# A change to a kernel

A Trainium2 kernel in raw Bass. Each change is traced through the code before it is run; then its result is given, and at the end why.

## The inputs

From the reference program:

~~~python
D_MODEL = 2048
BATCH = 1
SEQ = 256
DEPTH = 2
MEM_LEN = 256
EPS = 1e-6
ROPE_THETA = 10000.0
POOL_WINDOWS = (2, 4, 8, 16)
POOL_GROUPS = len(POOL_WINDOWS)
POOL_GC = D_MODEL // POOL_GROUPS
N_HEADS = 16
HEAD_DIM = D_MODEL // N_HEADS
IDX_HEADS = 16
IDX_DIM = 64
TOPK_MAX = 256
Q_BLOCK = 128
X_HEADS = 4
X_HEAD_DIM = 128
FFN_HIDDEN = ((8 * D_MODEL + 3 * 256 - 1) // (3 * 256)) * 256
ATTN_SPLITS = (N_HEADS * HEAD_DIM, HEAD_DIM, HEAD_DIM, IDX_HEADS * IDX_DIM, IDX_DIM, IDX_HEADS)
ATTN_IN = sum(ATTN_SPLITS)
N_POOL_LAYERS = (DEPTH + 1) // 2
N_ATTN_LAYERS = DEPTH // 2
HEAD_DIM_2 = 64
HALF_DIM = HEAD_DIM_2 // 2
N_MIXERS = 4
N_HEADS_PER_MIXER = 8
MIX_WIDTH = N_MIXERS * N_HEADS_PER_MIXER * HEAD_DIM_2
IN_COLS = 4 * MIX_WIDTH + N_HEADS_PER_MIXER
N_QK_NORMED = 3
RMS_EPS = 1e-6
DILATED_SEGMENTS = ((128, 1), (512, 4), (2048, 16))
MOBA_BLOCK = 256
MOBA_TOPK = 3
MOBA_Q_CHUNK = 64
NEG = -1e30
SCALE = HEAD_DIM_2 ** -0.5
_drawn_inputs = setup_inputs
def setup_inputs(seed=0):
    out = dict(first_inputs(seed))
    for name, value in second_inputs(seed + 1).items():
        if name != "x":
            out[name + "_2"] = value
    return out
def setup_inputs(seed=0):
    import zlib
    import numpy as np
    out = dict(_drawn_inputs(seed))
    spreads = {}
    factors = {'norm_xattn': 7.207,
     'norm_memory': 5.672,
     'norm_gain_2': 4.979,
     'q_norm_gain_2': 8.0,
     'k_norm_gain_2': 8.0}
    for name, (base, spread) in spreads.items():
        noise = np.random.default_rng([zlib.crc32(name.encode()), seed]).standard_normal(out[name].shape)
        drawn = base * np.exp(spread * noise) if base else spread * noise
        out[name] = jnp.asarray(drawn.astype(out[name].dtype))
    for name, factor in factors.items():
        out[name] = (out[name] * factor).astype(out[name].dtype)
    return out
~~~

## The kernel

This version passes the check below. Parts that the changes do not touch are left out, as marked.

~~~python
import numpy as np
import concourse.bass as bass
from concourse import mybir
from concourse.alu_op_type import AluOpType as ALU
from contextlib import ExitStack
F32 = mybir.dt.float32
F32R = mybir.dt.float32r
I32 = mybir.dt.int32
ACT = mybir.ActivationFunctionType
AX = mybir.AxisListType
P = 128
SEQ = 256
# ... lines 13 to 21 left out
CB = 512
# ... lines 23 to 37 left out
def program(nc, a):
    ctx = ExitStack()
    with ctx:
# ... lines 41 to 45 left out
        top = [base]
        def at(name, shape, off, dt=F32):
            return nc.alloc_sbuf_tensor_at(name, [P] + list(shape), dt, offset=off)
        def new(name, shape, dt=F32):
            off = top[0]
            top[0] += (4 * int(np.prod(shape)) + 31) // 32 * 32
            assert top[0] <= base + slab_bytes, (name, top[0] - base - slab_bytes)
            return at(name, shape, off, dt)
        x = new("x", [TB, D])
        actT_hi = new("actT_hi", [KT, SEQ], F32R)
        actT_lo = new("actT_lo", [KT, SEQ], F32R)
        w_raw = new("w_raw", [NS, UK * CB])
        w_hi = new("w_hi", [NS, UK * CB], F32R)
        w_lo = new("w_lo", [NS, UK * CB], F32R)
        SG = top[0]
        sg = new("sg", [TB, CB])
        hid = new("hid", [TB, CB])
        U = top[0]
        top[0] += 2 * HKT * SEQ * 4
        hidT_hi = at("hidT_hi", [HKT, SEQ], U, F32R)
        hidT_lo = at("hidT_lo", [HKT, SEQ], U + HKT * SEQ * 4, F32R)
        xn = at("xn", [TB, D], U)
        band = at("band", [4, 2, SEQ], U + 16384)
        pscale = at("pscale", [D], U + 65536)
        mem_s = at("mem_s", [TB, D], U + 49152)
        xkv = at("xkv", [TB, 1024], U + 45056)
        xkv1 = at("xkv1", [TB, 1024], U + 53248)
        xq = at("xq", [TB, 512], U + 24576)
        fgain = at("fgain", [D], U + 45056)
        ain = at("ain", [TB, ATTN_IN], U)
        def proj(r, m):
            return pall[:, 4 * r + m]
        kT = at("kT", [SEQ], U + 28672)
        kiT = at("kiT", [SEQ], U + 29696)
        selmask = at("selmask", [TB, SEQ], U + 30720)
        pall = at("pall", [16, TB, CB], U)
        yT_hi = at("yT_hi", [KT, SEQ], U + 16384, F32R)
        yT_lo = at("yT_lo", [KT, SEQ], U + 32768, F32R)
        SCR = U + 65536
        S2 = at("S2", [2, 4, SEQ], SCR)
        S3 = at("S3", [4, SEQ], SG + 4096)
        def S(n):
            return S3[:] if n % 3 == 2 else S2[:, n % 3]
        PT = at("PT", [2, 4, 2, P], SCR + 8192)
        qkT = at("qkT", [2, 4, SEQ], SCR + 16384)
        tmpA = at("tmpA", [2048], SCR)
        tmpB = at("tmpB", [2048], SCR + 8192)
# ... lines 93 to 103 stand in the diff
        gcols = new("gcols", [len(GAINS), KT])
        hgain = new("hgain", [2, 2, 3, 64])
        fbias = new("fbias", [2, TB, 8])
        pos = new("pos", [TB], I32)
        posf = new("posf", [TB])
        TABLES = top[0]
        sinT = new("sinT", [TB, 96])
        cosT = new("cosT", [TB, 96])
        ss = new("ss", [96])
        nv = new("nv", [96])
        rr = new("rr", [96])
        rt = new("rt", [96])
        rmem = new("rmem", [TB])
        rx = new("rx", [TB])
        fing = new("fing", [KT])
        nmx = new("nmx", [3, 4])
        sums = new("sums", [4, 4])
        rsum = new("rsum", [2, 4])
        wf = at("wf", [KT * 8], TABLES)
        wf_both = at("wf_both", [KT, 16], TABLES + KT * 8 * 4, F32R)
        fx = new("fx", [TB, 8])
        fl = new("fl", [TB, 8])
        lf = at("lf", [TB, 104], SG + 4096)
        sel = new("sel", [8], F32R)
        wis = at("wis", [TB, 16], SG + 1024)
        mx8 = new("mx8", [8])
        ncum = at("ncum", [SEQ], SG, F32R)
        fT = at("fT", [SEQ], SG + 2048)
        ang = at("ang", [TB, 96], U + 61440)
        rnd = at("rnd", [TB, 96], U + 62464)
        turnA = at("turnA", [256], SG + 1024)
        turnB = at("turnB", [256], SG + 3072)
        ropeA = at("ropeA", [1024], U + 32768)
        ropeB = at("ropeB", [1024], U + 36864)
        kidup = at("kidup", [TB, P], SCR)
        ixr = at("ixr", [2, 4, SEQ], SCR + 2048)
        isc = at("isc", [TB, SEQ], SCR + 10240)
        isw = at("isw", [SEQ], SCR + 12288)
        zero = at("zero", [SEQ], SCR + 13312)
        ps = ctx.enter_context(nc.psum_tensor("ps", [P, 8, 512], F32))
# ... lines 144 to 203 left out
        st_sp = sem("st_sp")
# ... lines 205 to 211 left out
        def add(name, wview, kts, pairs, cols, per_pair=2, width=CB):
# ... lines 213 to 223 left out
        add("kv0", wv(a["xattn_w_kv"][0]), [full] * 2, 1, two)
        add("pool", a["pool_w"].rearrange("l g (k p) n -> p (l g k) n", p=P), [four] * 4, 1, lambda i: (0,) * 4, 4)
        def add_xattn_ffn(l):
            add(f"xq{l}", wv(a["xattn_w_q"][l]), [full], 1, lambda i: (0,), 1)
            if l == 0:
                add("kv1", wv(a["xattn_w_kv"][1]), [full] * 2, 1, two)
            add(f"xo{l}", wv(a["xattn_w_o"][l]), [four] * 2, 2, two)
            add(f"fin{l}", wv(a["ffn_w_in"][l]), [full] * 2, HID // CB, lambda i: (i * CB, HID + i * CB))
            add(f"fout{l}", wv(a["ffn_w_out"][l]), [list(range(HKT))] * 2, 2, two)
        add_xattn_ffn(0)
        add("akv", wv(a["attn_w_in"][0]), [full] * 2, 1, lambda i: (4 * CB, 5 * CB))
        add("akv_end", wv(a["attn_w_in"][0]), [full], 1, lambda i: (6 * CB,), 1, ATTN_IN - 6 * CB)
        add("aq0", wv(a["attn_w_in"][0]), [full] * 2, 1, lambda i: (0, CB))
        add("aq1", wv(a["attn_w_in"][0]), [full] * 2, 1, lambda i: (2 * CB, 3 * CB))
        add("aout", wv(a["attn_w_out"][0]), [full] * 2, 2, two)
        add_xattn_ffn(1)
        for l in range(2):
            add(f"qk{l}", wv(a["w_in_2"][l]), [full] * 2, 2, lambda i: (2 * i * CB, (2 * i + 4) * CB))
            add(f"rest{l}", wv(a["w_in_2"][l]), [full] * NREST, 1, lambda i: tuple(c * CB for c in REST), NREST)
            add(f"out{l}", wv(a["w_out_2"][l]), [full] * 2, 2, two)
# ... lines 244 to 306 left out
        def dve_split(dve, us, i=0, body=0, first=False):
# ... lines 308 to 311 left out
            nc.vector.tensor_tensor(w_lo[:, v % NS], w_raw[:, v % NS], w_hi[:, v % NS].bitcast(F32),
                                    ALU.subtract).then_inc(w_lo_done, 1)
# ... lines 314 to 333 left out
        def pe_linear(pe, name, hi, lo, ready, ready0, k_off=0, mid=None, turned=None, unroll=False, rows=0):
            li = L[name]
            def body(i):
                for b in range(li.per_pair):
# ... lines 338 to 341 left out
                    for j in range(li.units):
# ... lines 343 to 348 left out
                        for kk in range(UK):
                            c = kk * li.width
                            for tb in range(TB):
                                if rows and i == 0 and b == 0 and j == 0 and kk == 0:
                                    pe.wait_ge(row_free[tb], rows)
                                for part, lhs in enumerate((hi, lo)):
                                    nc.tensor.matmul(
                                        ps[:, 2 * half + tb, 0:li.width], lhs[:, ks[kk], tb * P:(tb + 1) * P],
                                        w_hi[:, s, c:c + li.width],
                                        start=(j == 0 and kk == 0 and part == 0), stop=False)
                        pe.wait_ge(w_lo_done, us + 1 + i * li.body)
                        for kk in range(UK):
                            c = kk * li.width
                            for tb in range(TB):
                                mm = nc.tensor.matmul(
                                    ps[:, 2 * half + tb, 0:li.width], hi[:, ks[kk], tb * P:(tb + 1) * P],
                                    w_lo[:, s, c:c + li.width],
                                    start=False, stop=(j == li.units - 1 and kk == UK - 1))
                        mm.then_inc(w_used, 1)
# ... lines 368 to 373 left out
        def pe_rows(pe, name, hi, lo, k_off=0, ready=None, ready0=None, mid=None):
            li = L[name]
            def low(tb, j, s):
                for kk in range(UK):
                    k = UK * j + kk
                    mm = nc.tensor.matmul(ps[:, tb], hi[:, k + k_off, tb * P:(tb + 1) * P],
                                          w_lo[:, s, kk * CB:(kk + 1) * CB], start=False, stop=(k == KT - 1))
                return mm
            for e in range(li.per_pair):
                for j in range(li.units):
# ... lines 384 to 391 left out
                    for tb in range(TB):
# ... lines 393 to 396 left out
                        for kk in range(UK):
                            k = UK * j + kk
                            for part, lhs in enumerate((hi, lo)):
                                nc.tensor.matmul(ps[:, tb], lhs[:, k + k_off, tb * P:(tb + 1) * P],
                                                 w_hi[:, s, kk * CB:(kk + 1) * CB],
                                                 start=(k == 0 and part == 0), stop=False)
                        if not whole:
                            mm = low(tb, j, s)
                            if tb == 0:
                                mm.then_inc(row0_used, 1)
                    if whole:
                        pe.wait_ge(w_lo_done, us + 1)
                        for tb in range(TB):
                            mm = low(tb, j, s)
                    mm.then_inc(w_used, 1)
# ... lines 412 to 448 left out
        def vmark(ins):
            dve_n[0] += 1
            ins.then_inc(dve_step, 1)
        def vlink(ins):
            dve_n[0] += 1
            ins.then_inc(dve_step, 1)
            nc.vector.wait_ge(dve_step, dve_n[0])
# ... lines 456 to 478 left out
        def rstd(w, out=None):
            out = rr[:, 0:w] if out is None else out
            vlink(nc.vector.reciprocal(rr[:, 0:w], rt[:, 0:w]))
            vlink(nc.vector.tensor_tensor(rt[:, 0:w], rr[:, 0:w], rr[:, 0:w], ALU.mult))
            vlink(nc.vector.tensor_tensor(rt[:, 0:w], rt[:, 0:w], nv[:, 0:w], ALU.mult))
            vlink(nc.vector.tensor_scalar(rt[:, 0:w], rt[:, 0:w], -0.5, 1.5, ALU.mult, ALU.add))
            vlink(nc.vector.tensor_tensor(out, rr[:, 0:w], rt[:, 0:w], ALU.mult))
# ... lines 486 to 488 left out
        def dve_norm_steps(dve, name):
            n = NORMS.index(name)
            def variance():
                dve.wait_ge(sq_done, TB * (n + 1))
                nc.vector.tensor_scalar(nv[:, 0:TB], ss[:, 0:TB], 1.0 / D, EPS, ALU.mult, ALU.add).then_inc(var_done, 1)
# ... lines 494 to 496 left out
            def scales():
# ... lines 498 to 508 left out
                if name == "in0":
                    rstd(TB)
                    vlink(nc.vector.tensor_tensor(rx[:], rx[:], rr[:, 0:TB], ALU.mult))
# ... lines 512 to 521 left out
        RSTD = {n_: k + 1 for k, n_ in enumerate(n_ for n_ in NORMS if n_ not in ("mix0", "final"))}
# ... lines 523 to 541 left out
        def pe_turn(pe, name, src, ready, count, pool=False, part=None):
# ... lines 543 to 546 left out
            for c in range(*(part or (chunks,))):
# ... lines 548 to 551 left out
                for kk in range(2):
                    k = 2 * c + kk
                    if pool:
# ... lines 555 to 562 left out
                        mm = nc.tensor.matmul(out[:, o:o + P], src[:, 0, k * P:(k + 1) * P], band[:, g, 0, 0:P],
                                              start=True, stop=True)
                    else:
                        for h in range(TB):
# ... lines 567 to 569 left out
                            mm = nc.tensor.transpose(ps[:, 4 + c % 4, o:o + P], tile, ident[:])
                mm.then_inc(t_done, 1)
        def act_turn(act, name, gain=None, hi=None, k_off=0, part=None):
            t0, chunks = TS[name]
            hi = actT_hi if hi is None else hi
            if gain:
                act.wait_ge(gcols_in, 16)
            for c in range(*(part or (chunks,))):
                act.wait_ge(t_done, t0 + c + 1)
                k = 2 * c + k_off
                if gain is None:
                    nc.scalar.activation(hi[:, k:k + 2], ps[:, 4 + c % 4].rearrange("p (k t) -> p k t", k=2),
# ... lines 582 to 584 left out
                for kk in range(2):
                    ins = nc.scalar.activation(hi[:, k + kk], ps[:, 4 + c % 4, kk * SEQ:(kk + 1) * SEQ], ACT.Copy,
                                               scale=gcols[:, g, 2 * c + kk:2 * c + kk + 1])
                ins.then_inc(t_hi_done, 1)
        def dve_turn(dve, name, gain=None, hi=None, lo=None, k_off=0, part=None):
            t0, chunks = TS[name]
            hi, lo = (actT_hi, actT_lo) if hi is None else (hi, lo)
            for c in range(*(part or (chunks,))):
                dve.wait_ge(t_hi_done, t0 + c + 1)
                k = 2 * c + k_off
                if gain is None:
                    nc.vector.tensor_tensor(lo[:, k:k + 2], ps[:, 4 + c % 4].rearrange("p (k t) -> p k t", k=2),
                                            hi[:, k:k + 2].bitcast(F32), ALU.subtract).then_inc(t_lo_done, 1)
                    continue
                g = GAINS.index(gain)
                for kk in range(2):
                    ins = nc.vector.scalar_tensor_tensor(
                        out=lo[:, k + kk], in0=ps[:, 4 + c % 4, kk * SEQ:(kk + 1) * SEQ],
                        scalar=gcols[:, g, 2 * c + kk:2 * c + kk + 1],
                        in1=hi[:, k + kk].bitcast(F32), op0=ALU.mult, op1=ALU.subtract)
# ... lines 605 to 607 left out
        def pe_turn_x(pe, name, turned, i, b):
# ... lines 609 to 617 left out
            for c in range(2):
                for kk in range(2):
                    for h in range(TB):
                        o = kk * SEQ + h * P
                        k = 2 * c + kk
                        mm = nc.tensor.transpose(ps[:, 4 + 2 * p + c, o:o + P], stg[p][:, h, k * P:(k + 1) * P], ident[:])
                mm.then_inc(t_done, 1)
# ... lines 625 to 643 left out
        def dve_turn_x(dve, name, turned, i, b):
            t0 = TS[turned][0]
            e = block_no(name, i, b)
            for c in range(2):
                dve.wait_ge(t_hi_done, t0 + 2 * e + c + 1)
                for kk in range(2):
                    k = 2 * c + kk
                    hi, lo = x_home(turned, 4 * e + k)
                    ins = nc.vector.scalar_tensor_tensor(
                        out=lo, in0=ps[:, 4 + 2 * (b % 2) + c, kk * SEQ:(kk + 1) * SEQ], scalar=gain_of(turned, e, k),
                        in1=hi.bitcast(F32),
                        op0=ALU.mult, op1=ALU.subtract)
# ... lines 656 to 677 left out
        def dve_add_out(dve, name, turned):
            li = L[name]
            pool = name == "pool"
            def evac(i, b, used):
# ... lines 682 to 689 left out
                if pool:
                    sc = pscale[:, c0:c0 + CB].rearrange("p (o n) -> p o n", o=1).broadcast_to([P, TB, CB])
                    vlink(nc.vector.tensor_tensor(stg[b % 2][:], acc(b % 2), sc, ALU.mult))
                    nc.vector.tensor_tensor(stg[b % 2][:], xb, stg[b % 2][:], ALU.add).then_inc(stg_done, 1)
                else:
                    nc.vector.tensor_tensor(stg[b % 2][:], xb, acc(b % 2), ALU.add).then_inc(stg_done, 1)
# ... lines 696 to 709 left out
        def dve_last(dve, name):
            li = L[name]
            def evac(i, b, used):
                dve.wait_ge(w_used, used)
                xb = x[:, :, bass.ds(li.cols(i)[b], CB)]
                nc.vector.tensor_tensor(xb, xb, acc(b % 2), ALU.add).then_inc(acc_free[b % 2], 1)
# ... lines 716 to 722 left out
        def pe_ffn(pe, l):
            li = L[f"fin{l}"]
            h0 = NH * l
            def transposes(i):
                pe.wait_ge(hid_done, h0 + i)
                for j in range(4):
                    for h in range(TB):
                        mm = nc.tensor.transpose(ps[:, 4 + j // 2, (j % 2) * SEQ + h * P:(j % 2) * SEQ + (h + 1) * P],
                                                 hid[:, h, j * P:(j + 1) * P], ident[:])
                mm.then_inc(ht_done, 1)
            def body(i, first):
                for b in range(2):
# ... lines 735 to 744 left out
                    for j in range(li.units):
# ... lines 746 to 750 left out
                        for kk in range(UK):
                            k = UK * j + kk
                            for tb in range(TB):
                                for part, lhs in enumerate((actT_hi, actT_lo)):
                                    nc.tensor.matmul(
                                        ps[:, 2 * b + tb], lhs[:, k, tb * P:(tb + 1) * P],
                                        w_hi[:, s, kk * CB:(kk + 1) * CB], start=(k == 0 and part == 0), stop=False)
                        pe.wait_ge(w_lo_done, us + 1 + i * li.body)
                        for kk in range(UK):
                            k = UK * j + kk
                            for tb in range(TB):
                                mm = nc.tensor.matmul(
                                    ps[:, 2 * b + tb], actT_hi[:, k, tb * P:(tb + 1) * P],
                                    w_lo[:, s, kk * CB:(kk + 1) * CB], start=False, stop=(k == KT - 1))
                        mm.then_inc(w_used, 1)
# ... lines 766 to 802 left out
        def dve_ffn(dve, l):
            li = L[f"fin{l}"]
            h0 = NH * l
            def lo_part(i):
                dve.wait_ge(ht_hi_done, h0 + i)
                nc.vector.tensor_tensor(hidT_lo[:, bass.ds(4 * i - 4, 4)],
                                        ps[:, 4:6].rearrange("p b (j t) -> p (b j) t", j=2),
                                        hidT_hi[:, bass.ds(4 * i - 4, 4)].bitcast(F32), ALU.subtract)\
                    .then_inc(ht_lo_done, 1)
            def body(i, first):
# ... lines 813 to 823 left out
                for tb in range(TB):
                    ins = nc.vector.scalar_tensor_tensor(out=hid[:, tb], in0=ps[:, 2 + tb], scalar=rx[:, tb:tb + 1],
# ... lines 826 to 835 left out
        def pe_job(pe, job, psum=0):
# ... lines 837 to 843 left out
            for t, (src, col) in enumerate(job["src"]):
                mm = nc.tensor.transpose(ps[:, psum + col // 512, col % 512:col % 512 + P], src, ident[:])
            mm.then_inc(qt_done, 1)
# ... lines 847 to 851 left out
        def pe_scores(pe, un):
# ... lines 853 to 862 left out
            for h in range(4):
                o = ps[:, 2 + SLOT[h] // 2, (SLOT[h] % 2) * SEQ:(SLOT[h] % 2) * SEQ + nk]
                mm = nc.tensor.matmul(o, un["q"][h], un["k"][h], start=un["row"] is None,
                                      stop=un["row"] is None or h >= 2)
            mm.then_inc(sc_done, 1)
        def scores_ps(nk):
            return ps[:, 2:4].rearrange("p b (h n) -> p (b h) n", h=2)[:, :, 0:nk]
        def dve_scores(dve, un):
# ... lines 871 to 877 left out
            else:
                m = un["mask"].rearrange("p (o n) -> p o n", o=1).broadcast_to([P, 4, nk])
                nc.vector.scalar_tensor_tensor(out=out, in0=scores_ps(nk), scalar=un["scale"], in1=m,
                                               op0=ALU.mult, op1=ALU.add).then_inc(sc_read, 1)
# ... lines 882 to 891 left out
        def pe_probs(pe, un):
# ... lines 893 to 896 left out
            for h in range(4):
                for kb in range(nb):
                    t = h * nb + kb
                    mm = nc.tensor.transpose(ps[:, 4 + t // 4, (t % 4) * P:(t % 4 + 1) * P],
                                             S(n)[:, SLOT[h], kb * P:(kb + 1) * P], ident[:])
            mm.then_inc(pt_done, 1)
# ... lines 903 to 910 left out
        def pe_values(pe, un):
# ... lines 912 to 916 left out
            for h in range(4):
                for kb in range(nb):
                    t = h * nb + kb
                    mm = nc.tensor.matmul(ps[:, 6 + n % 2, h * hd:(h + 1) * hd], pt[:, t * P:(t + 1) * P],
                                          un["v"](h, kb), start=(kb == 0), stop=(kb == nb - 1))
            mm.then_inc(pv_done, 1)
        def dve_out(dve, un):
            n, hd = un["n"], un["hd"]
            dve.wait_ge(pv_done, n + 1)
            vlink(nc.vector.reciprocal(rsum[:, n % 2], sums[:, n % 4]))
# ... lines 927 to 1022 left out
        def head_ops(buf, which, h, lo, hi):
            return qkT[(h % 2) * 64:(h % 2) * 64 + 64, buf, 2 * which + h // 2, lo:hi]
        def mixer_units(l):
            out = []
            for t, (m, mask) in enumerate(((0, dilated), (2, causal), (3, causal))):
# ... lines 1028 to 1039 left out
                        out.append(dict(n=UN[0], keys=nk, hd=64, jobs=job["n"] + 1, new=[job] if tb == 0 else [],
                                        row=row, vals=in_rest(l, 8 + m), rown=l + 1,
                                        q=[head_ops(job["buf"], 0, h, tb * P, (tb + 1) * P) for h in range(4)],
                                        k=[head_ops(job["buf"], 1, h, 0, nk) for h in range(4)],
                                        mask=mask[:, tb, 0:nk], scale=0.125,
                                        v=lambda h, kb, m=m, c0=c0: proj(2, m)[:, kb, c0 + h * 64:c0 + (h + 1) * 64],
                                        out=proj(0, m)[:, tb, c0:c0 + 256].rearrange("p (h d) -> p h d", h=4)))
                        UN[0] += 1
            return out
        stages = {}
        stages["x0"] = xattn_units()
        stages["dj"] = dsa_jobs()
        stages["ix_end"] = JN[0]
        stages["dsa"] = dsa_units()
        stages["x1"] = xattn_units()
        for l in range(2):
            stages[f"m{l}"] = mixer_units(l)
        PIECES = range(4)
        def piece(q):
            p = 2 * (q % 2)
            return q // 2, p, stZ[:, p:p + 2], stW[:, p:p + 2], (q // 2) * 256 + p * 64
        def pe_stick_z(pe, l, q):
            g, p, _, _, _ = piece(q)
            buf = stages[f"s{l}"][g]["buf"]
            if q == 0:
                pe.wait_ge(qt_copied, stages[f"s{l}"][1]["n"] + 1)
            if q >= 2:
                pe.wait_ge(y_st, 4 * l + q - 1)
            for hh in range(2):
                h = p + hh
                nc.tensor.matmul(ps[:, 4 + p + hh, 0:256], head_ops(buf, 1, h, 0, P), head_ops(buf, 0, h, 0, SEQ),
                                 start=True, stop=True)
                mm = nc.tensor.matmul(ps[:, 4 + p + hh, 256:384], head_ops(buf, 1, h, P, SEQ),
                                      head_ops(buf, 0, h, P, SEQ), start=True, stop=True)
            mm.then_inc(st_z, 1)
        def pe_stick_r(pe, l, q):
            g, p, Z, W, _ = piece(q)
            pe.wait_ge(st_sp, 4 * l + q + 1)
# ... lines 1078 to 1086 stand in the diff
            pe.wait_ge(st_a, 4 * l + q + 1)
            for hh in range(2):
                v = [proj(2, 1)[:, kb, c0 + hh * 64:c0 + (hh + 1) * 64] for kb in range(2)]
                o0, o1 = (ps[:, 4 + p, tb * P + hh * 64:tb * P + (hh + 1) * 64] for tb in range(2))
                nc.tensor.matmul(o0, Z[:, hh, 0:P], v[0], start=True, stop=True)
                nc.tensor.matmul(o1, Z[:, hh, P:2 * P], v[0], start=True, stop=False)
                mm = nc.tensor.matmul(o1, Z[:, hh, 256:384], v[1], start=False, stop=True)
            mm.then_inc(st_o, 1)
        def pe_stick(pe, l, pos_):
            steps = {45: (pe_stick_z, 0), 47: (pe_stick_z, 1), 50: (pe_stick_r, 0), 52: (pe_stick_r, 1),
                     53: (pe_stick_v, 0), 55: (pe_stick_v, 1), 56: (pe_stick_z, 2), 58: (pe_stick_z, 3),
                     60: (pe_stick_r, 2), 62: (pe_stick_r, 3), 63: (pe_stick_v, 2), 65: (pe_stick_v, 3)}
            if pos_ == 43:
                pe.wait_ge(row_free[1], in_rest(l, 5))
                pe.wait_ge(o_done, stages[f"m{l}"][7]["n"] + 1)
            if pos_ in (43, 44):
                pe_job(pe, stages[f"s{l}"][pos_ - 43], psum=6)
            if pos_ == 53:
                pe.wait_ge(row_free[1], in_rest(l, 9))
            if pos_ in steps:
                step, q = steps[pos_]
                step(pe, l, q)
        def dve_stick(dve, l, pos_):
            def scores(q):
                g, p, Z, W, _ = piece(q)
                dve.wait_ge(st_z, 4 * l + q + 1)
                m = strictT[:].rearrange("p (o n) -> p o n", o=1).broadcast_to([P, 2, 384])
                vlink(nc.vector.scalar_tensor_tensor(out=Z, in0=ps[:, 4 + p:6 + p, 0:384], scalar=0.125, in1=m,
                                                     op0=ALU.mult, op1=ALU.add))
                nc.vector.scalar_tensor_tensor(out=W, in0=Z, scalar=-1.0, in1=Z, op0=ALU.mult,
                                               op1=ALU.min).then_inc(st_neg, 1)
# ... lines 1118 to 1125 stand in the diff
                nc.vector.tensor_tensor(Z, Z, ps[:, 2:4, 0:384], ALU.subtract).then_inc(st_d, 1)
            def out(q):
                g, p, Z, W, c0 = piece(q)
                dve.wait_ge(st_o, 4 * l + q + 1)
                nc.vector.tensor_copy(proj(0, 1)[:, :, c0:c0 + P],
                                      ps[:, 4 + p, 0:SEQ].rearrange("p (t n) -> p t n", t=2)).then_inc(y_st, 1)
            steps = {45: [(scores, 0)], 47: [(scores, 1)], 48: [(softplus, 0)], 50: [(weights, 0), (softplus, 1)],
                     52: [(weights, 1)], 53: [(out, 0)], 55: [(out, 1)], 56: [(scores, 2)], 58: [(scores, 3)],
                     59: [(softplus, 2)], 60: [(weights, 2)], 61: [(softplus, 3)], 62: [(weights, 3)],
                     63: [(out, 2)], 65: [(out, 3)]}
            for step, q in steps.get(pos_, []):
                step(q)
        def act_stick(act, l, pos_):
            def logs(q):
                g, p, Z, W, _ = piece(q)
                act.wait_ge(st_neg, 4 * l + q + 1)
                alink(nc.scalar.activation(W, W, ACT.Exp))
                nc.scalar.activation(W, W, ACT.Ln, bias=1.0).then_inc(st_ln, 1)
            def weights(q):
                g, p, Z, W, _ = piece(q)
                act.wait_ge(st_d, 4 * l + q + 1)
                nc.scalar.activation(Z, Z, ACT.Exp).then_inc(st_a, 1)
            steps = {46: (logs, 0), 48: (logs, 1), 51: (weights, 0), 53: (weights, 1), 57: (logs, 2), 59: (logs, 3),
                     61: (weights, 2), 63: (weights, 3)}
            if pos_ in (43, 44):
                act_job(act, stages[f"s{l}"][pos_ - 43], psum=6)
            if pos_ in steps:
                step, q = steps[pos_]
                step(q)
        def pe_beside_kv1(pe, pos_):
            units = stages["x0"]
            if pos_ == 0:
                pe_job(pe, units[0]["keys_job"], psum=6)
            if pos_ == 1:
                pe.wait_ge(row_free[1], ROWS["xq0"] + 1)
                pe_job(pe, units[0]["new"][0], psum=4)
            for s, un in zip((2, 4), units):
# ... lines 1163 to 1191 left out
        def pe_mixers(pe, l, pos_):
# ... lines 1193 to 1214 left out
            if pos_ in Y_TURNS:
                t = Y_TURNS.index(pos_)
                pe.wait_ge(y_gated, 3 * l + t + 1)
                pe_turn(pe, f"y{l}", pall, o_done, units[-1]["n"] + 1, part=(2 * t, 2 * t + 2))
        Y_TURNS = (88, 90, 93)
        def act_mixers(act, l, pos_):
# ... lines 1221 to 1228 left out
            if pos_ in Y_TURNS:
                t = Y_TURNS.index(pos_)
                act_turn(act, f"y{l}", None, yT_hi, part=(2 * t, 2 * t + 2))
        def dve_mixers(dve, l, pos_):
# ... lines 1233 to 1237 left out
            if pos_ in Y_TURNS:
                t = Y_TURNS.index(pos_)
                dve_turn(dve, f"y{l}", None, yT_hi, yT_lo, part=(2 * t, 2 * t + 2))
# ... lines 1241 to 1270 left out
        def rope(t1, t2, cos, sin, ta, tb_, eng=nc.vector, mark=vmark, link=vlink):
# ... lines 1272 to 1277 left out
            mark(eng.tensor_tensor(t1, t1, tb_, ALU.subtract))
            link(eng.tensor_tensor(t2, t2, ta, ALU.add))
# ... lines 1280 to 1296 left out
        def dve_angles(dve):
            dve.wait_ge(angles_in, 32)
            vlink(nc.vector.tensor_copy(posf[:], pos[:]))
            for tb in range(TB):
                vlink(nc.vector.tensor_scalar(ang[:, tb], inv[:], posf[:, tb:tb + 1], None, ALU.mult))
            vlink(nc.vector.tensor_scalar(rnd[:], ang[:], 1 / TWO_PI, MAGIC, ALU.mult, ALU.add))
            vlink(nc.vector.tensor_scalar(rnd[:], rnd[:], -MAGIC, None, ALU.add))
            for c in (C1, C2, C3):
                vlink(nc.vector.scalar_tensor_tensor(out=ang[:], in0=rnd[:], scalar=-c, in1=ang[:], op0=ALU.mult,
                                                     op1=ALU.add))
# ... lines 1307 to 1311 left out
        def dve_cosines(dve):
            dve.wait_ge(sin_done, 1)
            vlink(nc.vector.tensor_tensor(cosT[:], cosT[:], cosT[:], ALU.mult))
            vlink(nc.vector.tensor_scalar(cosT[:], cosT[:], -2.0, 1.0, ALU.mult, ALU.add))
        def cos_of(lo, hi):
            return lambda tb: cosT[:, tb, lo:hi]
        def sin_of(lo, hi):
            return lambda tb: sinT[:, tb, lo:hi]
        def dsa_index_in(dve):
# ... lines 1321 to 1324 left out
            for q in range(2):
                vmark(nc.vector.tensor_copy(kidup[:, :, q * 64:(q + 1) * 64], ain[:, :, KI0:KI0 + 64]))
            vmark(nc.vector.memset(zero[:], 0.0))
            vlink(nc.vector.tensor_scalar(wis[:], ain[:, :, WI0:WI0 + 16], 1.0 / 32, None, ALU.mult))
            dve.sem_inc(nat_done, 1)
        def pe_index(pe, pos_):
# ... lines 1331 to 1334 left out
            if 12 <= pos_ < 20:
# ... lines 1336 to 1342 left out
                for h in range(4):
# ... lines 1344 to 1346 left out
                    mm = nc.tensor.matmul(ps[:, b, c:c + nk],
                                          qiT[lo:lo + 64, hd // 2, tb * P:(tb + 1) * P], kiT[lo:lo + 64, 0:nk],
                                          start=True, stop=True)
                mm.then_inc(ix_done, 1)
# ... lines 1351 to 1362 left out
        def dve_index(dve, pos_):
# ... lines 1364 to 1369 left out
            for h in range(4):
                w = wis[:, tb, 4 * g + h:4 * g + h + 1]
                first = zero[:, 0:nk] if g == 0 and h == 0 else isc[:, tb, 0:nk]
                ins = nc.vector.scalar_tensor_tensor(out=isc[:, tb, 0:nk], in0=ixr[:, t % 2, SLOT[h], 0:nk], scalar=w,
                                                     in1=first, op0=ALU.mult, op1=ALU.add)
                if h < 3:
                    vlink(ins)
            ins.then_inc(ix_added, 1)
            dve.wait_ge(ix_added, t + 1)
        def dsa_select(dve):
            for tb in range(TB):
                nk = (tb + 1) * P
                sc = isc[:, tb, 0:nk]
                vlink(nc.vector.tensor_tensor(sc, sc, causal[:, tb, 0:nk], ALU.add))
                for q in range(TOPK // 8):
                    src = sc if q == 0 else isw[:, 0:nk]
                    vlink(nc.vector.max(mx8[:], src))
                    vlink(nc.vector.match_replace(isw[:, 0:nk], mx8[:], src, TAKEN))
                    yield
                vlink(nc.vector.tensor_scalar(isw[:, 0:nk], isw[:, 0:nk], TAKEN / 2, NEG, ALU.is_gt, ALU.mult))
                vlink(nc.vector.tensor_tensor(selmask[:, tb, 0:nk], isw[:, 0:nk], causal[:, tb, 0:nk], ALU.add))
# ... lines 1391 to 1403 left out
        def heads_square(dve, l, t, r, tmp):
# ... lines 1405 to 1410 left out
            vmark(nc.vector.tensor_tensor(v, proj_view(r, m), proj_view(r, m), ALU.mult))
        def heads_sum(dve, l, t, r, tmp):
            c = 32 * t + 16 * r
            dve.wait_ge(dve_step, dve_n[0])
            vlink(nc.vector.tensor_reduce(ss[:, c:c + 16], tmp.rearrange("p (h d) -> p h d", h=16), AX.X, ALU.add))
            if r == 1:
                b = slice(32 * t, 32 * t + 32)
                nc.vector.tensor_scalar(nv[:, b], ss[:, b], 1.0 / 64, EPS, ALU.mult, ALU.add).then_inc(hvar_done, 1)
# ... lines 1419 to 1422 left out
        def heads_root(dve, l, t):
            b = slice(32 * t, 32 * t + 32)
            dve.wait_ge(hsqrt_done, 3 * l + t + 1)
            vlink(nc.vector.reciprocal(rr[:, b], rt[:, b]))
            vlink(nc.vector.tensor_tensor(rt[:, b], rr[:, b], rr[:, b], ALU.mult))
            vlink(nc.vector.tensor_tensor(rt[:, b], rt[:, b], nv[:, b], ALU.mult))
            vlink(nc.vector.tensor_scalar(rt[:, b], rt[:, b], -0.5, 1.5, ALU.mult, ALU.add))
            vlink(nc.vector.tensor_tensor(rr[:, b], rr[:, b], rt[:, b], ALU.mult))
        def heads_scale(dve, l, t, r):
# ... lines 1432 to 1434 left out
            vlink(nc.vector.tensor_tensor(v, v, rb, ALU.mult))
        def heads_gain(dve, l, t, r):
            v = proj_view(r, NORMED[t])
            for tb in range(TB):
                g = over_heads(hgain[:, l, r, t], 8, 64)
                (vmark if tb == 0 else vlink)(nc.vector.tensor_tensor(v[:, tb], v[:, tb], g, ALU.mult))
# ... lines 1441 to 1450 left out
            if step in (5, 7):
                heads_scale(dve, l, t, (step - 5) // 2)
            if step in (6, 8):
                heads_gain(dve, l, t, (step - 6) // 2)
        def pool_heads(pool, l):
            for t, m in enumerate((0, 2)):
                pool.wait_ge(normed, 3 * l + t + 1)
                for r in range(2):
                    for _ in rope_heads(proj(r, m), 0, 8, 64, lambda tb: cs2[:, 0, tb], lambda tb: cs2[:, 1, tb],
                                        (turnA, turnB), eng=nc.gpsimd, mark=plink, link=plink):
                        pass
                pool.sem_inc(m_turned, 1)
        hvar_done = sem("hvar_done")
        hsqrt_done = sem("hsqrt_done")
        def forget_parts(act, dve, l):
            if act:
                act.wait_ge(wf_in, 16 * (l + 1))
                if l:
                    act.wait_ge(f_done, l)
                nc.scalar.activation(wf_both[:, :, 0:8], wf[:].rearrange("p (k n) -> p k n", n=8), ACT.Copy)\
                    .then_inc(wf_hi_done, 1)
            if dve:
                dve.wait_ge(wf_hi_done, l + 1)
                nc.vector.tensor_tensor(wf_both[:, :, 8:16], wf[:].rearrange("p (k n) -> p k n", n=8),
                                        wf_both[:, :, 0:8].bitcast(F32), ALU.subtract).then_inc(wf_lo_done, 1)
        def pe_forget(pe, l, pos_):
            if pos_ == 1:
                pe.wait_ge(wf_lo_done, l + 1)
                for k in range(KT):
                    nc.tensor.matmul(ps[0:16, 4, 0:SEQ], wf_both[:, k], actT_hi[:, k], start=(k == 0), stop=False)
                    mm = nc.tensor.matmul(ps[0:8, 4, 0:SEQ], wf_both[:, k, 0:8], actT_lo[:, k], start=False,
                                          stop=(k == KT - 1))
                mm.then_inc(f_done, 1)
            if pos_ == 5:
                pe.wait_ge(f_copied, l + 1)
                for tb in range(TB):
                    mm = nc.tensor.transpose(ps[:, 5, tb * 16:(tb + 1) * 16], fT[0:16, tb * P:(tb + 1) * P],
                                             ident[0:16, 0:16])
# ... lines 1489 to 1495 stand in the diff
            if pos_ == 9:
                act.wait_ge(fx_done, l + 1)
                alink(nc.scalar.activation(fl[:], fl[:], ACT.Exp))
                nc.scalar.activation(fl[:], fl[:], ACT.Ln, bias=1.0).then_inc(fl_done, 1)
        def dve_forget(dve, l, pos_):
            if pos_ == 3:
                dve.wait_ge(f_done, l + 1)
                nc.vector.tensor_copy(fT[0:16, :], ps[0:16, 4, 0:SEQ]).then_inc(f_copied, 1)
                vlink(nc.vector.memset(lf[:], 0.0))
            if pos_ == 7:
                dve.wait_ge(f_turned, l + 1)
                for tb in range(TB):
                    vlink(nc.vector.scalar_tensor_tensor(out=fx[:, tb], in0=ps[:, 5, tb * 16:tb * 16 + 8],
                                                         scalar=rx[:, tb:tb + 1], in1=fbias[:, l, tb],
                                                         op0=ALU.mult, op1=ALU.add))
                    vlink(nc.vector.scalar_tensor_tensor(out=fx[:, tb], in0=ps[:, 5, tb * 16 + 8:tb * 16 + 16],
                                                         scalar=rx[:, tb:tb + 1], in1=fx[:, tb],
                                                         op0=ALU.mult, op1=ALU.add))
                nc.vector.scalar_tensor_tensor(out=fl[:], in0=fx[:], scalar=-1.0, in1=fx[:], op0=ALU.mult,
                                               op1=ALU.min).then_inc(fx_done, 1)
            if pos_ == 11:
                dve.wait_ge(fl_done, l + 1)
                for c in range(0, 104, 32):
                    ins = nc.vector.scalar_tensor_tensor(out=lf[:, :, c:c + 8], in0=fx[:], scalar=0.0, in1=fl[:],
                                                         op0=ALU.min, op1=ALU.subtract)
                ins.then_inc(lf_done, 1)
            if pos_ == 15:
                dve.wait_ge(cum_done, l + 1)
                vlink(nc.vector.tensor_scalar(ncum[0:104, :], ps[0:104, 6, 0:SEQ], -8.0, None, ALU.mult))
                for r in (32, 96):
                    ins = nc.vector.scalar_tensor_tensor(out=ncum[r:r + 8, :], in0=ps[r:r + 8, 6, 0:SEQ], scalar=-8.0,
                                                         in1=ncum[r:r + 8, :].bitcast(F32), op0=ALU.mult,
                                                         op1=ALU.subtract)
                ins.then_inc(ncum_done, 1)
        PROJ = {}
        for n_ in ("akv_end", "aq0", "aq1", "xq1", "qk0", "qk1"):
            PROJ[n_] = len(PROJ) + 1
        CONSTS = [("causal", causal[:]), ("dilated", dilated[:]), ("tri", tri[:]), ("low", low[:]),
# ... lines 1534 to 1587 left out
        def _(pe):
            pe.wait_ge(ident_in, 16)
            pe_turn(pe, "mem", mem_s, mem_in[0], 16, part=(0, 2))
            for m in range(1, 4):
                owed["pe"].append(((0, 1, 3)[m - 1], lambda m=m: pe_turn(pe, "mem", mem_s, mem_in[m], 16,
                                                                         part=(2 * m, 2 * m + 2))))
# ... lines 1594 to 1621 left out
            pe_turn(pe, "ay", ain, o_done, n_dsa, part=(0, 4))
            owed["pe"] += [(t, lambda t=t: pe_turn(pe, "ay", ain, o_done, n_dsa, part=(4 + 2 * t, 6 + 2 * t)))
# ... lines 1624 to 1626 left out
            for l in range(2):
# ... lines 1628 to 1636 left out
                owed["pe"].append((1, lambda l=l, n=last_unit: pe_turn(pe, f"y{l}", pall, o_done, n + 1, part=(6, 8))))
# ... lines 1638 to 1640 left out
        def _(act):
            act_split(act, 0, first=True)
            act_turn(act, "mem", "mem", part=(0, 2))
            act_split(act, 1, first=True)
            act_split(act, 2, first=True)
            act_turn(act, "mem", "mem", part=(2, 4))
            act_split(act, 3, first=True)
            owed["act"] += [(1, lambda: act_turn(act, "mem", "mem", part=(4, 6))),
                            (3, lambda: act_turn(act, "mem", "mem", part=(6, 8)))]
# ... lines 1650 to 1686 left out
            act_turn(act, "ay", None, hidT_hi, YT, part=(0, 4))
            owed["act"] += [(t, lambda t=t: act_turn(act, "ay", None, hidT_hi, YT, part=(4 + 2 * t, 6 + 2 * t)))
# ... lines 1689 to 1692 left out
            for l in range(2):
# ... lines 1694 to 1709 left out
                owed["act"].append((1, lambda l=l: act_turn(act, f"y{l}", None, yT_hi, part=(6, 8))))
# ... lines 1711 to 1715 left out
        def _(dve):
# ... lines 1717 to 1719 left out
                .then_inc(fing_done, 1)
            dve.wait_ge(ident_in, 16)
            vlink(nc.vector.tensor_copy(sel[0:104], ident[0:104, 104:112]))
            for r in range(0, 104, 32):
                vmark(nc.vector.tensor_copy(sel[r:r + 8], ident[r:r + 8, r:r + 8]))
            dve_turn(dve, "mem", "mem", part=(0, 2))
            dve_split(dve, 1, first=True)
            dve_split(dve, 2, first=True)
            dve_turn(dve, "mem", "mem", part=(2, 4))
            dve_split(dve, 3, first=True)
            owed["dve"] += [(1, lambda: dve_turn(dve, "mem", "mem", part=(4, 6))),
                            (3, lambda: dve_turn(dve, "mem", "mem", part=(6, 8)))]
            owed["dve"] += dve_norm_steps(dve, "mem") + [(7, lambda: dve_angles(dve))]
            norm = dve_norm_steps(dve, "mix0")
            def in_kv0(i, b, j):
                if b == 1 and j == 1:
                    dve_cosines(dve)
                for at_, step in norm:
                    if b == 1 and at_ == j:
                        step()
            split_turns(dve, dve_split, "kv0", mid=in_kv0)
            dve_turn(dve, "mix0", "mix0", hidT_hi, hidT_lo, YT)
            dve_add_out(dve, "pool", "xattn0")
            owed["dve"] += dve_norm_steps(dve, "xattn0")
            dve_rows(dve, "xq0")
            dve_rows(dve, "kv1", mid=lambda pos_: dve_beside_kv1(dve, pos_))
            def xo_ffn(l):
                dve_add_out(dve, f"xo{l}", f"ffn{l}")
                owed["dve"] += dve_norm_steps(dve, f"ffn{l}")
                dve_ffn(dve, l)
            xo_ffn(0)
            def xattn(l):
                owed["dve"] += dve_norm_steps(dve, f"xattn{l}")
                split_turns(dve, dve_split, f"xq{l}")
                dve_attend(dve, stages[f"x{l}"])
                dve_turn(dve, f"xy{l}", None, hidT_hi, hidT_lo, YT)
                xo_ffn(l)
            def beside(work, steps):
# ... lines 1758 to 1763 stand in the diff
            index_in = dsa_index_in(dve)
            def in_aq0(i, b, j):
                if b == 0:
                    beside(index_in, 3)
                dve_index(dve, 8 * b + j)
            split_turns(dve, dve_split, "aq0", mid=in_aq0)
            select = dsa_select(dve)
            def in_aq1(i, b, j):
                dve_index(dve, 16 + 8 * b + j)
                if 8 * b + j >= 4:
                    beside(select, 2)
            split_turns(dve, dve_split, "aq1", mid=in_aq1)
            beside(select, 100)
            dve.sem_inc(nat_done, 1)
            dve_attend(dve, stages["dsa"])
            dve_turn(dve, "ay", None, hidT_hi, hidT_lo, YT, part=(0, 4))
            owed["dve"] += [(t, lambda t=t: dve_turn(dve, "ay", None, hidT_hi, hidT_lo, YT,
                                                     part=(4 + 2 * t, 6 + 2 * t))) for t in range(2)]
            dve_add_out(dve, "aout", "xattn1")
            xattn(1)
            owed["dve"] += dve_norm_steps(dve, "final")
            for l in range(2):
                owed["dve"] += dve_norm_steps(dve, f"in{l}")
                forget_parts(None, dve, l)
                def in_qk_dve(i, b, j):
                    pos_ = 16 * i + 8 * b + j
                    dve_forget(dve, l, pos_ - 8)
                    steps = {9: (0, 0), 10: (0, 1), 17: (0, 2), 18: (0, 3), 20: (0, 4), 21: (0, 5), 22: (0, 6),
                             23: (0, 7), 24: (0, 8), 25: (1, 0), 26: (1, 1)}
                    if pos_ in steps:
                        dve_heads(dve, l, *steps[pos_])
                split_turns(dve, dve_split, f"qk{l}", mid=in_qk_dve, unroll=True)
                def in_rest_dve(pos_):
                    steps = {1: (1, 2), 2: (1, 3), 4: (1, 4), 5: (1, 5), 6: (1, 6), 7: (1, 7), 8: (1, 8),
                             49: (2, 0), 51: (2, 1), 56: (2, 2), 57: (2, 3), 60: (2, 4), 61: (2, 5), 62: (2, 6),
                             63: (2, 7), 64: (2, 8)}
                    dve_mixers(dve, l, pos_)
                    dve_stick(dve, l, pos_)
# ... lines 1802 to 1805 left out
                owed["dve"].append((1, lambda l=l: dve_turn(dve, f"y{l}", None, yT_hi, yT_lo, part=(6, 8))))
# ... lines 1807 to 1810 left out
def shape_constants():
# ... lines 1812 to 1823 left out
    c["tri"] = np.concatenate([(s[:, None] <= s[None, :]), np.ones((P, P))], axis=1).astype(f)
    c["low"] = (s[:, None] >= s[None, :]).astype(f)
# ... lines 1826 to 1868 left out
~~~

## The check

Each version is built for the chip and then run in the instruction-level simulator with its race detector on. The run must end, and the outputs must be finite and agree with the reference within bounds. A version can fail by a data race, a semaphore race, a deadlock, NaN or inf, wrong values, a read of memory that it has not written, or a refusal by the build. The simulator fills memory that was never written with NaN and refuses most reads of bytes that still belong to an earlier tile.

## Change 1, to the kernel above

~~~diff
--- before.py
+++ after.py
@@ -93,11 +93,15 @@
         qiT = at("qiT", [8, SEQ], SCR + 16384)
         stZ = at("stZ", [4, 384], SCR)
         stW = at("stW", [4, 384], SCR + 6144)
+        stW_lo = at("stW_lo", [4, 384], SCR + 6144, F32R)
+        stW_hi = [at("stW_hi0", [2, 384], SCR + 12288, F32R), at("stW_hi1", [2, 384], SG + 4096, F32R)]
         ident = new("ident", [P])
         causal = new("causal", [TB, SEQ])
         dilated = new("dilated", [TB, SEQ])
         tri = new("tri", [2 * P])
         low = new("low", [P])
+        ones_r = at("ones_r", [P], top[0] - 3 * 512 + 512, F32R)
+        low_r = at("low_r", [P], top[0] - 512, F32R)
         strictT = new("strictT", [384])
         cs2 = new("cs2", [2, TB, 32])
         inv = new("inv", [96])
@@ -1078,9 +1082,12 @@
             if q >= 1:
                 pe.wait_ge(st_d, 4 * l + q)
             for hh in range(2):
-                nc.tensor.matmul(ps[:, 2 + hh, 0:256], low[:], W[:, hh, 0:256], start=True, stop=False)
-                nc.tensor.matmul(ps[:, 2 + hh, 128:256], tri[:, P:2 * P], W[:, hh, 256:384], start=False, stop=True)
-                mm = nc.tensor.matmul(ps[:, 2 + hh, 256:384], low[:], W[:, hh, 256:384], start=True, stop=True)
+                parts = (stW_hi[p // 2], stW_lo[:, p:p + 2])
+                for n, part in enumerate(parts):
+                    nc.tensor.matmul(ps[:, 2 + hh, 0:384], low_r[:], part[:, hh], start=(n == 0), stop=False)
+                for n, part in enumerate(parts):
+                    mm = nc.tensor.matmul(ps[:, 2 + hh, 128:256], ones_r[:], part[:, hh, 256:384], start=False,
+                                          stop=(n == 1))
             mm.then_inc(st_r, 1)
         def pe_stick_v(pe, l, q):
             g, p, Z, W, c0 = piece(q)
@@ -1118,8 +1125,10 @@
             def softplus(q):
                 g, p, Z, W, _ = piece(q)
                 dve.wait_ge(st_ln, 4 * l + q + 1)
-                nc.vector.scalar_tensor_tensor(out=W, in0=Z, scalar=0.0, in1=W, op0=ALU.max,
-                                               op1=ALU.add).then_inc(st_sp, 1)
+                hi = stW_hi[p // 2]
+                vmark(nc.vector.scalar_tensor_tensor(out=hi[:], in0=Z, scalar=0.0, in1=W, op0=ALU.max, op1=ALU.add))
+                vlink(nc.vector.scalar_tensor_tensor(out=W, in0=Z, scalar=0.0, in1=W, op0=ALU.max, op1=ALU.add))
+                nc.vector.tensor_tensor(stW_lo[:, p:p + 2], W, hi[:].bitcast(F32), ALU.subtract).then_inc(st_sp, 1)
             def weights(q):
                 g, p, Z, W, _ = piece(q)
                 dve.wait_ge(st_r, 4 * l + q + 1)
@@ -1489,7 +1498,8 @@
                 mm.then_inc(f_turned, 1)
             if pos_ == 13:
                 pe.wait_ge(lf_done, l + 1)
-                nc.tensor.matmul(ps[0:104, 6, 0:SEQ], lf[:, 0], tri[:], start=True, stop=False)
+                nc.tensor.matmul(ps[0:104, 6, 0:P], lf[:, 0], tri[:, 0:P], start=True, stop=False)
+                nc.tensor.matmul(ps[0:104, 6, P:SEQ], lf[:, 0], ones_r[:].bitcast(F32), start=False, stop=False)
                 nc.tensor.matmul(ps[0:104, 6, P:SEQ], lf[:, 1], tri[:, 0:P], start=False, stop=True)\
                     .then_inc(cum_done, 1)
         def act_forget(act, l, pos_):
@@ -1758,6 +1768,8 @@
                 for _ in range(steps):
                     next(work, None)
             dve.wait_ge(consts_in, 16 * len(CONSTS))
+            vmark(nc.vector.tensor_copy(low_r[:], low[:]))
+            vlink(nc.vector.tensor_copy(ones_r[:], tri[:, P:2 * P]))
             owed["dve"] += dve_norm_steps(dve, "mix1")
             split_turns(dve, dve_split, "akv")
             split_turns(dve, dve_split, "akv_end")
~~~

### Trace

1. The hunks in order.
- Allocations: `stW_lo` [4, 384] F32R at SCR+6144 (the bytes of `stW`), `stW_hi0` at SCR+12288, `stW_hi1` at SG+4096, `ones_r` at top−1024, `low_r` at top−512.
- `pe_stick_r`: three fp32 matmuls per `hh` become four F32R matmuls into banks 2 and 3, with other start flags; `st_sp`, `st_d`, `st_r` are as before.
- `softplus`: one VectorE instruction becomes three, writing `hi`, `W`, `stW_lo`; `dve_step` gains two increments per call.
- `pe_forget` at position 13: the first matmul into bank 6 is split in two, the second reading `ones_r` as F32.
- VectorE main stream: two copies, `low` into `low_r` and `tri[:, P:2P]` into `ones_r`.

2. Addresses. `tri` is 1024 bytes and `low` 512, so after both `top[0]` = tri+1536. `ones_r` sits at top−1536+512 = tri+512, the ones half of `tri`. `low_r` sits at top−512, which is `low`. Both copies are in place. `top[0]` does not grow.
`stW` spans SCR+6144 to SCR+12288. `stW_hi0` takes 3072 bytes, SCR+12288 to SCR+15360, below `qkT` at SCR+16384. It overlaps `PT` (8192 to 16384), `tmpB`, `isc`, `isw` and `zero`. `stW_hi1` spans SG+4096 to SG+7168, over `hid`, `S3` and `lf` (832 bytes).

3. The two copies. They follow `dve.wait_ge(consts_in, 16 * len(CONSTS))`, so the DMAs of `tri` and `low` have landed. The values are 0 and 1, exact in any float format. The `vlink` waits for `dve_step` to count both copies. Their TensorE readers sit behind `lf_done` and `st_sp`, which VectorE increments later, so both names are written before the first read. After the change no printed line reads `low` or `tri[:, P:2P]` under the old name; `pe_forget` reads only `tri[:, 0:P]`.

4. `softplus`, ordering inside VectorE. Instruction one reads `Z` and `W` and writes `hi`, and marks. Instruction two rewrites `W` in place with the same expression, and its `vlink` waits for the count that includes both. Instruction three reads `W` and `hi` after that wait, which closes both read-after-write pairs. Does instruction two overwrite `W` before instruction one has read it? No wait lies between them. The Trainium skill, "PSUM — Partial Sum Buffer", states that the VectorE queue is strict FIFO, which gives issue order only. Both stream the same pattern in the same mode, the read leading the write. Whether the detector flags this same-engine write-after-read is not stated, so a small risk stays open. `dve_n` is raised inside `vmark` and `vlink`, so later waits on `dve_step` stay consistent.

5. Reuse of `stW_hi` across q. `piece` gives p = 0, 2, 0, 2, hence buffers hi0, hi1, hi0, hi1. With l = 0, `softplus(2)` at position 59 rewrites hi0, last read by `pe_stick_r(0)`. `weights(0)` at position 50 waited `st_r` ≥ 1, which the last matmul of that call increments, and it precedes position 59 in the VectorE stream. `softplus(3)` at 61 follows `weights(1)` at 52, which waited `st_r` ≥ 2. The same waits cover `scores(2)` and `scores(3)` rewriting `W` over `stW_lo`. For l = 1 the counts shift by 4 and the pattern repeats.

6. Old owners of the new bytes. `lf` of layer l is read by TensorE at `pe_forget` 13, and VectorE waits `cum_done` ≥ l+1 before the rest phase, so `softplus(1)` comes after. For l = 1 the `memset(lf)` follows `weights(3)` of layer 0, which waited `st_r` ≥ 4. `PT` and `S3` belong to mixer units. TensorE waits `o_done` ≥ unit 7 + 1 at position 43, then increments `st_z` at 45, and `softplus` follows through `st_neg` and `st_ln`. The first eight units are therefore finished with both buffers.
Do later units write `PT` or `S3` while hi0 or hi1 is live, positions 48 to 62? `S2` (SCR to +8192) lies under `stZ`, and `PT[0]` (8192 to 12288) lies under `stW`, both live until position 63 or later. Units that rotate through `n % 3` and two `PT` slots cannot run through that window without meeting them. Also unchecked is `tmp` of `dve_heads(2, ·)` at positions 49 to 57: `tmpA` and `tmpB` overlap `stZ` and `stW`, so another buffer must be passed. The schedule of units 8 onward and that `tmp` are left out; a clash at SG+4096 cannot be shown or excluded from printed lines.

7. Accumulation in `pe_stick_r`, bank 2+hh. The first matmul has `start=True` over columns 0:384, all 128 partitions. It clears the bank's bits, overwrites and sets the bits of 0:384. The second adds `low_r`ᵀ·lo over 0:384. The next two add ones ᵀ·hi and onesᵀ·lo of columns 256:384 into 128:256, where bits are set. The old result was lowᵀ·W on 0:256 and 256:384, plus onesᵀ·W[256:384] on 128:256. With W = hi + lo the sums match. The width 384 is within one bank. Shapes: `part[:, hh]` is [128, 384] for both parts. `lo` is W − hi rounded again, the same split used for weights, with the stationary side exact. Columns 0:128 and 256:384 are never covered by a `stop=True` matmul; the stop flag falls on 128:256 only. The PSUM page says `last_mm` has no observable effect. The wait `st_d` ≥ 4l+q, guarding banks 2 and 3 against `weights`, is unchanged, and `st_r` still rides the last matmul.

8. `pe_forget` 13, bank 6, partitions 0:104. Matmul one starts on 0:P and clears the bits of the whole bank on all four quadrants. Matmul two has `start=False` on P:SEQ, where bits are now clear, so it overwrites with `lf[:, 0]`ᵀ·ones. Matmul three adds `lf[:, 1]`ᵀ·`tri[:, 0:P]`. This equals the old result and is the idiom of one start per bank with disjoint columns. Both operands of matmul two are F32 through the bitcast.

9. Operand legality. Here the F32R operands come from writers under the F32R name: `low_r` and `ones_r` from the copies, `hi` from a `scalar_tensor_tensor`, `stW_lo` from a `tensor_tensor`. Both kinds of instruction write F32R tensors in `dve_turn`. Each new matmul pairs F32R with F32R and writes 128 partitions. All new VectorE operands are SBUF and start at partition 0. The bytes of `stW_lo` are also written as F32 under `stW`, and `low_r` by a DMA under `low`; the Trainium skill does not say how the build treats such aliases, though the F32R write is last before each read.

10. Weighing. No fault is certain on the printed lines. Possible ones, in order of meeting: a build refusal over F32R aliases; a refusal over unstopped columns; a flagged write-after-read on `W` in step 4; a clash of `stW_hi1` or `stW_hi0` with `S3`, `PT` or the unseen `tmp`. The riskiest new access is the write of `stW_hi1` over `S3`, closed on its earlier side by `pe.wait_ge(o_done, stages[f"m{l}"][7]["n"] + 1)`. The forecast is a pass, with moderate confidence.

Verdict before the run: it passes the check (chance of passing: 62 in 100).

### Result

The version passed the check. It also gave the right result on a Trainium2 chip.

## Why change 1 passed

A near version read memory that it had not written, or went out of bounds:

~~~text
RuntimeError: Attempt to read data for sbuf tensor tri_89 (id: 47) accessed memory that's potentially conflicting with
  - ones_r_91 (line 48, 
~~~

From that version to this one:

~~~diff
--- before.py
+++ after.py
@@ -1499,5 +1499,6 @@
             if pos_ == 13:
                 pe.wait_ge(lf_done, l + 1)
-                nc.tensor.matmul(ps[0:104, 6, 0:SEQ], lf[:, 0], tri[:], start=True, stop=False)
+                nc.tensor.matmul(ps[0:104, 6, 0:P], lf[:, 0], tri[:, 0:P], start=True, stop=False)
+                nc.tensor.matmul(ps[0:104, 6, P:SEQ], lf[:, 0], ones_r[:].bitcast(F32), start=False, stop=False)
                 nc.tensor.matmul(ps[0:104, 6, P:SEQ], lf[:, 1], tri[:, 0:P], start=False, stop=True)\
                     .then_inc(cum_done, 1)
~~~

The deciding place is the alias on `tri`. `ones_r` is allocated at `top[0] - 3 * 512 + 512`; with `tri` at 1024 bytes and `low` at 512, that is tri+512, the half `tri[:, P:2 * P]`. After `tensor_copy(ones_r[:], tri[:, P:2 * P])` those 512 bytes per partition were last written under `ones_r`.

The rule comes from the check and the message: the simulator refuses most reads under one name of bytes that now belong to another, this matmul's read of `tri[:]` among them. The near version kept the forget-gate matmul on `tri[:]`, whose 256 columns include that half; its message names this pair, `tri_89` against `ones_r_91`. In the kernel before the change the same line was safe, because no `ones_r` existed.

This version reads `tri[:, 0:P]` for columns 0:P and `ones_r[:].bitcast(F32)` for P:SEQ, each under its last writer's name.

The split keeps the sum. The Trainium skill, "PSUM — Partial Sum Buffer", states that a starting matmul clears the written-bits of the whole bank on the quadrants it writes; 104 partitions cover all four. So the `start=False` matmul overwrites P:SEQ and the third adds. The chip run gave the right result.

The bytes hold 1.0 under either name, so the near version would likely be right on a chip (not run).

The trace in hindsight. Step 3 decided it: with the address from step 2 (tri+512), it checked that printed reads of `tri` touch only `tri[:, 0:P]`. Step 8 closed the split matmul's flags.

Step 3's "no printed line reads `low` or `tri[:, P:2P]` under the old name" is false as worded: one new copy reads `low` and the other reads `tri[:, P:2P]`.

Three smaller statements are also false, without touching the verdict. Step 2 lists `isc` among the overlaps of `stW_hi0`, but `isc` takes 2048 bytes from SCR+10240 and ends at SCR+12288, where `stW_hi0` begins. Step 6 has `stW` live until position 63 or later, but its last reader is `pe_stick_r` 3 at position 62; only `stZ` lives longer. Step 9 says that each new matmul pairs F32R with F32R and writes 128 partitions, but the new ones in `pe_forget` are F32 with F32, as step 8 says of the second, and write 104 partitions.

Step 6 rested on left-out lines (later mixer units, `tmp`); steps 4 and 9 left detector and build behaviour open. The pass settles these for the check: no refusal over F32R aliases or unstopped columns, no flagged write-after-read on `W`, no clash on `stW_hi0` or `stW_hi1`. The correct chip run does not prove the `W` order for every timing.

To carry over. When a change allocates an F32R alias over part of an existing constant and rewrites it in place, list every remaining read of the old tensor, whole-tensor reads such as `tri[:]` included, and check that none spans the rewritten bytes under the old name.
